# A change to a kernel

A Trainium2 kernel in Tile for eight cores. Each change is traced through the code before it is run; then its result is given, and at the end why.

## The inputs

From the reference program:

~~~python
D_MODEL = 1024
BATCH = 1
SEQ = 1024
DEPTH = 1
CHUNK = 64
EPS = 1e-6
RWKV_HEAD = 64
RWKV_HEADS = 8
RWKV_WIDTH = RWKV_HEADS * RWKV_HEAD
DECAY_LORA = 64
ICLR_LORA = 64
GATE_LORA = 128
GN_EPS = 64e-5
MLSTM_HEADS = 4
MLSTM_DK = 64
MLSTM_DV = 128
MLSTM_QK = MLSTM_HEADS * MLSTM_DK
MLSTM_WIDTH = MLSTM_HEADS * MLSTM_DV
CONV_WIDTH = 4
GATE_SOFTCAP = 15.0
MIX_WIDTH = RWKV_WIDTH + MLSTM_WIDTH
RWKV_COLS = 3 * RWKV_WIDTH + DECAY_LORA + ICLR_LORA + GATE_LORA
MLSTM_COLS = 2 * MLSTM_QK + 2 * MLSTM_WIDTH + 2 * MLSTM_HEADS
IN_COLS = RWKV_COLS + MLSTM_COLS
N_GROUPS = 4
EXPERTS_PER_GROUP = 8
N_EXPERTS = N_GROUPS * EXPERTS_PER_GROUP
TOP_K = 2
D_EXPERT = 256
kernel_name = 'hybrid_rwkv7_mlstm_hmoe_block'
~~~

The reference program's inputs, by name, type and shape, before any split over the cores:

~~~text
x: bfloat16 [1, 1024, 1024]
c: bfloat16 [1, 1024]
ada_w: bfloat16 [1, 1024, 6144]
ada_b: bfloat16 [1, 6144]
mix_norm_w: bfloat16 [1, 1024]
w_in: bfloat16 [1, 1024, 3336]
rwkv_mu: bfloat16 [1, 1792]
rwkv_w0: bfloat16 [1, 512]
rwkv_w_up: bfloat16 [1, 64, 512]
rwkv_a0: bfloat16 [1, 512]
rwkv_a_up: bfloat16 [1, 64, 512]
rwkv_g_up: bfloat16 [1, 128, 512]
rwkv_k_k: bfloat16 [1, 512]
rwkv_k_a: bfloat16 [1, 512]
rwkv_r_k: bfloat16 [1, 8, 64]
rwkv_gn_w: bfloat16 [1, 512]
rwkv_gn_b: bfloat16 [1, 512]
mlstm_conv_w: bfloat16 [1, 4, 512]
mlstm_conv_b: bfloat16 [1, 512]
mlstm_i_b: bfloat16 [1, 4]
mlstm_f_b: bfloat16 [1, 4]
mlstm_hn_w: bfloat16 [1, 512]
w_out: bfloat16 [1, 1024, 1024]
ffn_norm_w: bfloat16 [1, 1024]
moe_w_group: bfloat16 [1, 1024, 4]
moe_b_group: bfloat16 [1, 4]
moe_w_router: bfloat16 [1, 1024, 32]
moe_b_router: bfloat16 [1, 32]
moe_w_gate: bfloat16 [1, 32, 1024, 256]
moe_w_up: bfloat16 [1, 32, 1024, 256]
moe_w_down: bfloat16 [1, 32, 256, 1024]
final_norm_w: bfloat16 [1024]
~~~

## The kernel

This version passes the check below. Parts that the changes do not touch are left out, as marked.

~~~python
import concourse.bass as bass
from concourse import mybir
F32 = mybir.dt.float32
BF = mybir.dt.bfloat16
I32 = mybir.dt.uint32
FH = mybir.dt.float16
ALU = mybir.AluOpType
AF = mybir.ActivationFunctionType
AX = mybir.AxisListType
ALL = ("core_a", "core_b", "hbm")
GROUPS = [list(range(8))]
DECAY_C = 0.6065306597126334
# ... lines 13 to 32 left out
def exchange(tc, out_ap, in_ap, stream=None, **kw):
    with tc.collective(replica_groups=GROUPS, shared_outs=[out_ap],
                       shared_ins=[in_ap] if "reduce" in kw else [], sems=1, stream=stream) as cc:
        (recv,) = cc.sems
        inc = cc.remote_dma_broadcast_einops(out_ap, in_ap, remote_sem=recv, **kw)
        cc.wait_inc(recv, inc, acquire=[out_ap],
                    acquire_for_writing=[in_ap] if "reduce" in kw else [])
def kernel(tc, ins, outs):
    nc = tc.nc
    out = outs[0]
    pid = nc.partition_id()
    hid = pid // 2
    V, A, G, T, SP = nc.vector, nc.scalar, nc.gpsimd, nc.tensor, nc.sync
# ... lines 46 to 49 left out
    with tc.sbuf_pool(name="const", bufs=1) as cp, tc.sbuf_pool(name="mid", bufs=1) as mp, \
            tc.psum_pool(name="ps", bufs=8) as pp, \
            tc.tile_pool(name="dram", bufs=1, space=bass.MemoryType.DRAM) as dp:
        def ps(dt=F32, n=512):
            return pp.tile([128, n], dt, name="psb", tag="psb")
        def ct(shape, dt=F32, name=None, pool=cp):
            return pool.tile(shape, dt, name=name, tag=name)
        ms = tc.manual_schedule(engines={mybir.EngineType.PE, mybir.EngineType.DVE, mybir.EngineType.Activation})
        ms.__enter__()
        sA = tc.sbuf_pool(name="stA", bufs=1, side="right")
        ap_ = sA.__enter__()
        sE = tc.sbuf_pool(name="stE", bufs=1)
        ae_ = sE.__enter__()
        warm = ct([1, 2], F32, "warm")
        V.memset(warm[:], 0.0)
        A.activation(out=warm[:, 1:2], in_=warm[:, 0:1], func=AF.Tanh)
        rows = lambda ap: ap.rearrange("(j p) -> j p", p=128)
        prC = ct([8, 128], BF, "prC")
        SP.dma_start(out=prC[:], in_=rows(ins["c"][0, :]))
        adaw = ct([128, 8, 768], BF, "adaw", ae_)
        adaw_v = ins["ada_w"][0].rearrange("(j p) c -> p j c", p=128)
        for q in range(2):
# ... lines 72 to 85 stand in the diff
            SP.dma_start(out=prow[3 + i:4 + i, 0:64], in_=ins[n][0].unsqueeze(0))
        SP.dma_start(out=prow[7:8, 0:64], in_=ins["rwkv_r_k"][0])
        for i, n in enumerate(("rwkv_gn_w", "rwkv_gn_b", "mlstm_hn_w")):
            SP.dma_start(out=prow[8 + i:9 + i, 0:64], in_=ins[n][0].unsqueeze(0))
        SP.dma_start(out=prow[11:13, :], in_=rows(ins["rwkv_mu"][0, 1536:1792]))
        SP.dma_start(out=prow[13:17, :].rearrange("k (h c) -> k h c", h=2),
                    in_=ins["mlstm_conv_w"][0].rearrange("k (h c) -> k h c", h=2)[:, :, bass.ds(hid * 64, 64)])
        SP.dma_start(out=prow[17:18, :].rearrange("k (h c) -> k h c", h=2),
                    in_=ins["mlstm_conv_b"][0:1, :].rearrange("k (h c) -> k h c", h=2)[:, :, bass.ds(hid * 64, 64)])
        ifb_b = ct([8, 2], BF, "ifb_b")
        SP.dma_start(out=ifb_b[:, 0:1], in_=ins["mlstm_i_b"][0, bass.ds(hid, 1)].unsqueeze(0).to_broadcast([8, 1]))
        SP.dma_start(out=ifb_b[:, 1:2], in_=ins["mlstm_f_b"][0, bass.ds(hid, 1)].unsqueeze(0).to_broadcast([8, 1]))
        wa_b = ct([128, 64], BF, "wa_b")
        SP.dma_start(out=wa_b[0:64, :], in_=ins["rwkv_w_up"][0])
# ... lines 100 to 111 stand in the diff
        G.affine_select(out=ident[:], in_=ident[:], pattern=[[-1, 128]], compare_op=ALU.not_equal,
                        fill=1.0, base=0, channel_multiplier=1)
        identb = ct([128, 128], BF, "identb")
        V.tensor_copy(out=identb[:], in_=ident[:])
        ones = ct([128, 128], F32, "ones")
        V.memset(ones[:], 1.0)
        mhalf = ct([128, 16], F32, "mhalf")
        V.memset(mhalf[:], -0.5)
        bdo = ct([128, 128], F32, "bdo")
        V.memset(bdo[:], 0.0)
        V.memset(bdo[0:64, 0:64], 1.0)
        V.memset(bdo[64:128, 64:128], 1.0)
        mstr = ct([128, 2, 128], F32, "mstr")
        G.affine_select(out=mstr[:, 0, :], in_=bdo[:], pattern=[[1, 128]], compare_op=ALU.is_gt,
                        fill=0.0, base=0, channel_multiplier=-1)
        G.affine_select(out=mstr[:, 1, :], in_=bdo[:], pattern=[[1, 128]], compare_op=ALU.is_ge,
                        fill=0.0, base=0, channel_multiplier=-1)
        mones = ct([128, 128], FH, "mones")
        V.memset(mones[:], -1.0)
        ident16 = ct([128, 128], FH, "ident16")
        V.tensor_copy(out=ident16[:], in_=ident[:])
# ... lines 133 to 155 left out
        for q in range(2):
            V.tensor_copy(out=id64[64 * q:64 * q + 64, :], in_=ident[64 * q:64 * q + 64, 64 * q:64 * q + 64])
# ... lines 158 to 168 left out
        xTo = ct([128, 8, 128], BF, "xTo", ae_)
        xT = ct([128, 8, 1024], BF, "xT", ap_)
        rbo = ct([128, 128], F32, "rbo", ae_)
        rb = ct([128, 1024], F32, "rb", ap_)
        def rstd_of(src, tagp, n, eps, width, mp=None):
            junk = ct([128, 1024], F32, "sqj", mp)
            ss = ct([128, 1], F32, tagp + "ss")
            A.activation(out=junk[:, 0:width], in_=src, func=AF.Square, accum_out=ss[:])
            V.tensor_scalar(out=ss[:], in0=ss[:], scalar1=1.0 / n, scalar2=eps, op0=ALU.mult, op1=ALU.add)
            r = ct([128, 1], F32, tagp + "r")
            G.tensor_tensor(out=r[:], in0=ss[:], in1=mhalf[:, 0:1], op=ALU.pow)
            return r
        def x_T(R):
            pt = pp.tile([128, 1024], BF, name="psb", tag="psb")
            for j in range(8):
                T.transpose(pt[:, 128 * j:128 * j + 128],
                            xt[:, 128 * j:128 * j + 128] if R < 0 else xall[:, R, 128 * j:128 * j + 128], identb[:])
            pv = pt[:, :].rearrange("p (j t) -> p j t", j=8)
            dst = xTo[:] if R < 0 else xT[:, :, 128 * R:128 * R + 128]
            if R % 2 == 0:
# ... lines 189 to 205 stand in the diff
        V.tensor_copy(out=cc[:], in_=pA[:, 0:8])
        sg = ct([128, 8], F32, "sg")
        A.activation(out=sg[:], in_=cc[:], func=AF.Tanh, scale=0.5)
        sc = ct([128, 8], F32, "sc")
        V.tensor_scalar(out=sg[:], in0=sg[:], scalar1=0.5, scalar2=0.5, op0=ALU.mult, op1=ALU.add)
        V.tensor_mul(out=sc[:], in0=sg[:], in1=cc[:])
        def split3(dst, src, tagp):
            V.tensor_copy(out=dst[:, :, 0], in_=src)
            d1 = ct([128, 8], F32, tagp + "d1")
            V.tensor_tensor(out=d1[:], in0=src, in1=dst[:, :, 0], op=ALU.subtract)
            V.tensor_copy(out=dst[:, :, 1], in_=d1[:])
# ... lines 217 to 237 stand in the diff
        wse = wsend[:].rearrange("p (h two) f -> p h two f", two=2)
        V.tensor_copy(out=wsend[:, :, 0:64], in_=v8(0))
        V.tensor_copy(out=wsend[:, :, 64:128], in_=v8(512))
        A.copy(out=wsend[:, :, 128:192], in_=v8(1024))
        A.copy(out=wsend[:, :, 192:256], in_=v8(RW + 1024))
        h4 = lambda c0, n: wrows[:, c0:c0 + 4 * n].rearrange("p (h f) -> p h f", h=4)
        for two in range(2):
            V.tensor_copy(out=wse[:, :, two, 256:320], in_=h4(RW, 64))
            V.tensor_copy(out=wse[:, :, two, 320:384], in_=h4(RW + 256, 64))
            V.tensor_copy(out=wse[:, :, two, 512:514],
                          in_=wrows[:, RW + 1536:RW + 1544].rearrange("p (g h) -> p h g", g=2))
# ... lines 249 to 261 stand in the diff
        aT = ct([128, 2, 8], F32, "aT")
        for i, off in ((0, 8), (1, 32)):
            V.scalar_tensor_tensor(out=aT[:, i, :], in0=modf[:, off:off + 8], scalar=1.0, in1=pcA[:, 8 * i:8 + 8 * i],
                                   op0=ALU.add, op1=ALU.mult)
        sh3 = ct([128, 8, 3], BF, "sh3")
        split3(sh3, modf[:, 0:8], "sh")
        whi = ct([128, 8, 770], BF, "whi", ap_)
        wlo = ct([128, 8, 770], FH, "wlo", ap_)
        def split_w(src, s0, c0, n, js=range(8)):
            for j in js:
                A.activation(out=whi[:, j, c0:c0 + n], in_=src[:, j, s0:s0 + n], func=AF.Copy, scale=aT[:, 0, j:j + 1])
                V.scalar_tensor_tensor(out=wlo[:, j, c0:c0 + n], in0=src[:, j, s0:s0 + n], scalar=aT[:, 0, j:j + 1],
                                       in1=whi[:, j, c0:c0 + n], op0=ALU.mult, op1=ALU.subtract)
        split_w(wl, 0, 514, 256)
        pbB = ps()
        for j in range(8):
            st, sp_ = j == 0, j == 7
            T.matmul(pbB[0:3, 256:512], lhsT=sh3[:, j, :], rhs=wl[:, j, :], start=st, stop=sp_)
        brl = ct([3, 256], F32, "brl", ae_)
        V.tensor_copy(out=brl[:], in_=pbB[0:3, 256:512])
        pbc = ps()
        for i in range(2):
            T.matmul(pbc[:, i:i + 1], lhsT=brl[:, 128 * i:128 * i + 128], rhs=ones[0:3, 0:1], start=True, stop=True)
        lb = ct([128, 2], F32, "lb")
        V.tensor_copy(out=lb[:], in_=pbc[:, 0:2])
        lsend = ct([128, 2, 128], F32, "lsend", ae_)
        for i in range(2):
            p_ = ps()
            for j in range(8):
                for (w_, st, sp_) in ((whi, j == 0, False), (wlo, False, j == 7)):
                    T.matmul(p_[:, 0:128], lhsT=w_[:, j, 514 + 128 * i:642 + 128 * i], rhs=xTo[:, j, :], start=st, stop=sp_)
            V.tensor_tensor(out=lsend[:, i, :], in0=p_[:, 0:128], in1=rbo[:], op=ALU.mult)
            V.tensor_scalar(out=lsend[:, i, :], in0=lsend[:, i, :], scalar1=lb[:, i:i + 1], scalar2=None, op0=ALU.add)
# ... lines 295 to 303 stand in the diff
            pt = ps()
            for q in range(4):
                T.matmul(pt[:, 128 * q:128 * q + 128], lhsT=ones[:], rhs=dg[:, 4 * hh + q, :], start=True, stop=True)
            A.copy(out=rb[:, 512 * hh:512 * hh + 512], in_=pt[:])
        pad = {n: ct([128, 513], F32, "pad" + n, mp) for n in "rkv"}
        oraw = ct([128, 1024], F32, "oraw", mp)
        qraw = ct([128, 1027], F32, "qraw", mp)
        VG = ct([128, 8, 130], F32, "VG", mp)
        def proj(c0, hh):
            p_ = ps()
            for j in range(8):
                for (w_, st, sp_) in ((whi, j == 0, False), (wlo, False, j == 7)):
                    T.matmul(p_[:], lhsT=w_[:, j, c0:c0 + 128], rhs=xT[:, j, 512 * hh:512 * hh + 512], start=st, stop=sp_)
            return p_
        def fold(p_, base, t, hh):
            V.tensor_tensor(out=t[64 * hh:64 * hh + 64, 1:513], in0=p_[base:base + 64, :],
                            in1=rb[base:base + 64, 512 * hh:512 * hh + 512], op=ALU.mult)
        def edge(t, i):
            V.tensor_copy(out=t[0:64, 0:1], in_=nfb[0:64, i:i + 1])
            V.tensor_copy(out=t[64:128, 0:1], in_=t[0:64, 512:513])
        V.tensor_copy(out=prow[0:11, 64:128], in_=prow[0:11, 0:64])
        pP = pp.tile([128, 64], BF, name="psb", tag="psb")
        T.transpose(pP[:, 0:18], prow[:], identb[0:18, 0:18])
        pcol = ct([128, 18], F32, "pcol")
        V.tensor_copy(out=pcol[:], in_=pP[:, 0:18])
        pom = ct([128, 18], F32, "pom")
        V.tensor_scalar(out=pom[:], in0=pcol[:], scalar1=-1.0, scalar2=1.0, op0=ALU.mult, op1=ALU.add)
        col = lambda i: pcol[:, i:i + 1]
        om = lambda i: pom[:, i:i + 1]
        w0, a0, k_k, k_a, r_k, gn_w, gn_b, hn_w = (col(i) for i in range(3, 11))
        cvw = pcol[:, 13:18]
        ph = ct([128, 18], F32, "ph")
        V.tensor_scalar(out=ph[:], in0=pcol[:], scalar1=0.5, scalar2=None, op0=ALU.mult)
        w0h, a0h, kah, hnh = (ph[:, i:i + 1] for i in (3, 4, 6, 10))
        kao = ct([128, 1], F32, "kao")
        V.tensor_scalar(out=kao[:], in0=kah, scalar1=-1.0, scalar2=1.0, op0=ALU.mult, op1=ALU.add)
        ifb = ct([8, 2], F32, "ifb")
        V.tensor_scalar(out=ifb[:], in0=ifb_b[:], scalar1=1.0 / 15.0, scalar2=None, op0=ALU.mult)
        wa = ct([128, 64], F32, "wa")
# ... lines 343 to 353 stand in the diff
            T.matmul(pbA[0:3, 0:384], lhsT=sh3[:, j, :], rhs=wrecv[:, j, 0:384], start=st, stop=sp_)
        pbB = ps()
        for j in range(8):
            st, sp_ = j == 0, j == 7
            T.matmul(pbB[0:3, 0:130], lhsT=sh3[:, j, :], rhs=wrecv[:, j, 384:514], start=st, stop=sp_)
        brw = ct([3, 514], F32, "brw", ap_)
        A.copy(out=brw[:, 0:384], in_=pbA[0:3, 0:384])
        A.copy(out=brw[:, 384:514], in_=pbB[0:3, 0:130])
        pbc = ps()
        for i in range(3):
            for hf in range(2):
                T.matmul(pbc[64 * hf:64 * hf + 64, i:i + 1], lhsT=brw[:, 64 * i:64 * i + 64], rhs=ones[0:3, 0:1], start=True, stop=True)
        for i in range(2):
            T.matmul(pbc[:, 3 + i:4 + i], lhsT=brw[:, 128 + 128 * i:256 + 128 * i], rhs=ones[0:3, 0:1], start=True, stop=True)
        pbv = ps()
        T.matmul(pbv[:, 0:130], lhsT=ones[0:3, :], rhs=brw[:, 384:514], start=True, stop=True)
        fb = ct([128, 5], F32, "fb")
        V.tensor_copy(out=fb[:], in_=pbc[:, 0:5])
        nfb = ct([128, 5], F32, "nfb")
        V.tensor_scalar(out=nfb[:], in0=fb[:], scalar1=-1.0, scalar2=None, op0=ALU.mult)
        vmb = ct([128, 130], F32, "vmb")
        V.tensor_copy(out=vmb[:], in_=pbv[:, 0:130])
        cvb = ct([128, 2], F32, "cvb")
        V.tensor_reduce(out=cvb[:, 0:1], in_=cvw[:, 0:4], axis=AX.X, op=ALU.add)
        V.scalar_tensor_tensor(out=cvb[:, 1:2], in0=cvb[:, 0:1], scalar=fb[:, 4:5], in1=cvw[:, 4:5], op0=ALU.mult, op1=ALU.add)
        fbh = ct([128, 1], F32, "fbh")
        V.tensor_scalar(out=fbh[:], in0=fb[:, 3:4], scalar1=0.5, scalar2=None, op0=ALU.mult)
        def proj_vo():
            for hh in range(2):
                p_ = proj(128, hh)
                fold(p_, 0, pad["v"], hh)
                V.tensor_tensor(out=oraw[64:128, 512 * hh:512 * hh + 512], in0=p_[64:128, :],
                                in1=rb[64:128, 512 * hh:512 * hh + 512], op=ALU.mult)
                yield
            edge(pad["v"], 2)
        def proj_qk():
            for hh in range(2):
                p_ = proj(256, hh)
                V.tensor_tensor(out=qraw[:, 3 + 512 * hh:515 + 512 * hh], in0=p_[:], in1=rb[:, 512 * hh:512 * hh + 512],
                                op=ALU.mult)
                yield
            V.tensor_copy(out=qraw[:, 0:3], in_=nfb[:, 4:5].to_broadcast([128, 3]))
        def proj_vm():
            for R in range(8):
                p_ = ps()
                for j in range(8):
                    for (w_, st, sp_) in ((whi, j == 0, False), (wlo, False, j == 7)):
                        T.matmul(p_[:, 0:130], lhsT=xT[:, j, 128 * R:128 * R + 128], rhs=w_[:, j, 384:514], start=st, stop=sp_)
                V.scalar_tensor_tensor(out=VG[:, R, :], in0=p_[:, 0:130], scalar=mod[:, R, 6:7], in1=vmb[:],
                                       op0=ALU.mult, op1=ALU.add)
                yield
        def misc_a():
# ... lines 406 to 412 left out
            for half in range(2):
                G.dma_start(out=wout[64 * half:64 * half + 64, :, :],
                             in_=ins["w_out"][0, 512 * half:512 * half + 512, :].rearrange("(r p) d -> p r d", p=64))
            return wout
        wr = ct([128, 8, 36], BF, "wr")
        G.dma_start(out=wr[:, :, 0:4], in_=ins["moe_w_group"][0].rearrange("(j p) c -> p j c", p=128))
        G.dma_start(out=wr[:, :, 4:36], in_=ins["moe_w_router"][0].rearrange("(j p) c -> p j c", p=128))
        brow = ct([128, 36], BF, "brow")
        G.dma_start(out=brow[:, 0:4], in_=ins["moe_b_group"][0:1, :].to_broadcast([128, 4]))
        G.dma_start(out=brow[:, 4:36], in_=ins["moe_b_router"][0:1, :].to_broadcast([128, 32]))
        fwb = ct([128, 1024], BF, "fwb")
        G.dma_start(out=fwb[:], in_=ins["final_norm_w"][:].unsqueeze(0).to_broadcast([128, 1024]))
        def misc_b():
# ... lines 426 to 431 left out
            T.transpose(pmr[0:32, 0:128], mrw[:].rearrange("p a j -> p (a j)"), ident[:])
            mrt = ct([32, 128], F32, "mrt", ap_)
            A.copy(out=mrt[:], in_=pmr[0:32, 0:128])
            mdr = dp.tile([4, 1024], F32, name="mdr")
            SP.dma_start(out=mdr[:, :].rearrange("a (j p) -> (a j) p", p=128), in_=mrt[:])
            return mrw, mdr
        def late_rows():
# ... lines 439 to 441 left out
            SP.dma_start(out=gm[:], in_=mdr[0:2, :].unsqueeze(0).to_broadcast([128, 2, 1024]))
            SP.dma_start(out=shr[:], in_=mdr[2:3, :].to_broadcast([128, 1024]))
            SP.dma_start(out=gfr[:], in_=mdr[3:4, :].to_broadcast([128, 1024]))
# ... lines 445 to 460 left out
        SHARE = {"PTe": "at", "Pe": "bt", "Qe": "kt", "Qh": "bh", "P2": "kh", "Q2": "sq", "RHS": "lw", "SA": "lg", "DT32": "qsg", "UW": "shtmpf", "qtm": "shtmpf", "rkp": "sq", "PT": "sig", "WM": "cs",
                 "X": "csp", "D": "rn", "DT": "kkn", "AT16": "eGm", "yr": "eG", "kw": "kr", "yc0": "rr", "yc1": "km"}
# ... lines 463 to 465 left out
        S_ = {}
# ... lines 467 to 484 left out
        idb = ident[:].unsqueeze(1).to_broadcast([128, 8, 128])
        id16b = ident16[:].unsqueeze(1).to_broadcast([128, 8, 128])
        def rw_prep():
# ... lines 488 to 490 left out
            yield
# ... lines 492 to 497 left out
            yield
            kr = shift(pad["k"], 1, "kr")
            sq = xt_([128, 512], "sq")
            A.activation(out=sq[:], in_=kr[:], func=AF.Square, scale=k_k)
            sig = xt_([128, 512], "sig")
            A.activation(out=sig[:], in_=pw[:], func=AF.Tanh, bias=w0h, scale=0.5)
            V.tensor_scalar(out=sig[:], in0=sig[:], scalar1=0.5, scalar2=0.5, op0=ALU.mult, op1=ALU.add)
            at = xt_([128, 512], "at")
            A.activation(out=at[:], in_=pa[:], func=AF.Tanh, bias=a0h, scale=0.5)
            rr = shift(pad["r"], 0, "rr")
            yield
            pn = ps()
            T.matmul(pn[:], lhsT=bdo[:], rhs=sq[:], start=True, stop=True)
            rn = xt_([128, 512], "rn")
            V.tensor_scalar(out=rn[:], in0=pn[:], scalar1=1e-24, scalar2=None, op0=ALU.max)
            cs = xt_([128, 512], "cs")
            V.tensor_tensor_scan(out=cs[:], data0=rmask[:], data1=sig[:], initial=0.0, op0=ALU.mult, op1=ALU.add)
            csp = xt_([128, 512], "csp")
            V.tensor_tensor(out=csp[:], in0=cs[:], in1=sig[:], op=ALU.subtract)
            km = xt_([128, 512], "km")
            V.tensor_scalar(out=km[:], in0=at[:], scalar1=kah, scalar2=kao[:], op0=ALU.mult, op1=ALU.add)
# ... lines 519 to 535 stand in the diff
            V.scalar_tensor_tensor(out=kkn[:], in0=kr[:], scalar=k_k, in1=rn[:], op0=ALU.mult, op1=ALU.mult)
            eGm = xt_([128, 512], "eGm")
            A.activation(out=eGm[:], in_=cs[:], func=AF.Exp, scale=DECAY_C)
            A.activation(out=csp[:], in_=csp[:], func=AF.Exp, scale=-DECAY_C)
            eG = xt_([128, 512], "eG")
            A.activation(out=eG[:], in_=cs[:], func=AF.Exp, scale=-DECAY_C)
            KR = xt_([128, 4, 2, 128], "KR")
            bt = xt_([128, 512], "bt")
            V.scalar_tensor_tensor(out=bt[:], in0=at[:], scalar=1.0, in1=kkn[:], op0=ALU.add, op1=ALU.mult)
            V.scalar_tensor_tensor(out=bt[:], in0=bt[:], scalar=0.5, in1=eGm[:], op0=ALU.mult, op1=ALU.mult)
            V.tensor_tensor(out=KR[:, :, 0, :], in0=v4(kkn), in1=v4(csp), op=ALU.mult)
            V.tensor_tensor(out=KR[:, :, 1, :], in0=v4(rr), in1=v4(eG), op=ALU.mult)
            kt = xt_([128, 512], "kt")
            V.tensor_mul(out=kt[:], in0=km[:], in1=eGm[:])
            gC = c8(eG)[:, :, 63:64].to_broadcast([128, 8, 64])
            bh = xt_([128, 512], "bh")
            V.tensor_tensor(out=c8(bh), in0=c8(bt), in1=gC, op=ALU.mult)
            kh = xt_([128, 512], "kh")
            V.tensor_tensor(out=c8(kh), in0=c8(kt), in1=gC, op=ALU.mult)
            S_.update(locals())
            yield
# ... lines 557 to 569 left out
            S_.update(locals())
            yield
        def rw_main():
            KR, bt, kt, bh, kh, vr, dE, dEe = (S_[n] for n in ("KR", "bt", "kt", "bh", "kh", "vr", "dE", "dEe"))
# ... lines 574 to 577 left out
            for b in (0, 4, 1, 5, 2, 6, 3, 7):
# ... lines 579 to 588 left out
                for i, srct in enumerate((KR[P_, k, 0, :], bh[P_, C_], kh[P_, C_], vr[P_, C_])):
                    T.transpose(p3[:, 64 * i:64 * i + 64], srct, ident[P_, P_])
                A.copy(out=TM[:, b].rearrange("p i c -> p (i c)"), in_=p3[:, 0:256])
                yield
# ... lines 593 to 603 left out
            pd0 = pp.tile([128, 1024], FH, name="psb", tag="psb")
            for b in range(8):
                T.transpose(pd0[:, 128 * b:128 * b + 128], DT[:, b], ident16[:])
            A.copy(out=D[:].rearrange("p b t -> p (b t)"), in_=pd0[:])
            yield
# ... lines 609 to 615 left out
            for lv in range(1, 6):
# ... lines 617 to 619 left out
                for q in range(2):
# ... lines 621 to 624 left out
                    A.copy(out=fl(X, q), in_=px[:])
# ... lines 626 to 638 left out
                yield
# ... lines 640 to 643 left out
            for q in range(2):
# ... lines 645 to 648 left out
                A.copy(out=fl(SA, q), in_=px[:])
            yield
# ... lines 651 to 656 left out
            yield
# ... lines 658 to 663 left out
            yield
# ... lines 665 to 674 left out
            b3 = lambda p_: p_[:].rearrange("p (b c) -> p b c", c=64)
# ... lines 676 to 684 left out
            A.copy(out=Qe[O_], in_=b3(pq_)[O_])
            yield
# ... lines 687 to 696 left out
            for q in range(2):
                h_, s_ = slice(64 * q, 64 * q + 64), slice(4 * q, 4 * q + 4)
                A.copy(out=P2[h_, s_], in_=b3(p2a)[h_, s_])
                V.tensor_copy(out=Q2[h_, s_], in_=b3(p2b)[h_, s_])
            for q in range(2):
                h_, s_ = slice(64 * q, 64 * q + 64), slice(4 * q, 4 * q + 4)
                V.tensor_tensor(out=PTe[h_, s_], in0=dEe[h_, s_], in1=b3(pr_)[h_, s_], op=ALU.add)
                A.copy(out=Qh[h_, s_], in_=Qe[O_, s_])
            yield
# ... lines 706 to 711 left out
            S_.update(locals())
            yield
        def rw_chain():
            TM, UW, WM, AT, AK, P2, Q2, PTe, Qh, hr = (S_[n] for n in ("TM", "UW", "WM", "AT", "AK", "P2", "Q2", "PTe", "Qh", "hr"))
            S = xt_([128, 17, 64], "S")
            yr = xt_([128, 8, 64], "yr")
            V.memset(S[0:64, 0, :], 0.0)
# ... lines 719 to 721 left out
            S_.update(locals())
            for b in range(8):
                k = b % 4
                h_ = hr(b)
                if b < 7:
                    p1 = ps()
                    n_ = hr(b + 1)
                    T.matmul(p1[n_, 0:64], lhsT=P2[h_, b, :], rhs=S[h_, 2 * b, :], start=True, stop=True)
                    V.tensor_tensor(out=S[n_, 2 * b + 2, :], in0=Q2[h_, b, :], in1=p1[n_, 0:64], op=ALU.add)
                p1 = ps()
                T.matmul(p1[h_, 0:64], lhsT=PTe[h_, b, :], rhs=S[h_, 2 * b, :], start=True, stop=True)
                V.tensor_tensor(out=S[h_, 2 * b + 1, :], in0=Qh[h_, b, :], in1=p1[h_, 0:64], op=ALU.add)
# ... lines 734 to 736 left out
                A.copy(out=yr[:, b, :], in_=py[:, 0:64])
                yield
                p2 = ps()
                for cc_ in range(2):
                    T.matmul(p2[64 * cc_:64 * cc_ + 64, 0:64], lhsT=WM[h_, k, 64 * cc_:64 * cc_ + 64],
                             rhs=S[h_, 2 * b + cc_, :], start=True, stop=True)
# ... lines 743 to 745 left out
                yield
                if k == 3:
                    rs_half(mv[:, b - 3:b + 1, 1], grs[:, b - 3:b + 1], 64e-5, 1.0, "g%d" % (b // 4))
                    yield
# ... lines 750 to 758 left out
        def ml_prep():
# ... lines 760 to 763 left out
            for d in (1, 2, 3):
# ... lines 765 to 767 left out
                yield
            A.activation(out=qtm[:], in_=qk[:], func=AF.Tanh, scale=0.5)
            G.tensor_tensor(out=qtm[:], in0=qtm[:], in1=qk[:], op=ALU.mult)
            yield
            G.tensor_tensor(out=qk[:], in0=qtm[:], in1=qk[:], op=ALU.add)
            yield
            q8 = qk[0:64, :].rearrange("p (c t) -> p c t", t=128)
            kq = xt_([64, 8, 128], "kq")
            A.copy(out=kq[:].rearrange("p c t -> p (c t)"), in_=qk[64:128])
            S_["q8"], S_["kq"] = q8, kq
            yield
        def ml_gates():
            gp = ps()
            for g_ in range(2):
                T.transpose(gp[0:8, 128 * g_:128 * g_ + 128], VG[:, :, 128 + g_], ident[:])
            gates = xt_([8, 2, 128], "gates")
            for g_ in range(2):
                A.activation(out=gates[:, g_, :], in_=gp[0:8, 128 * g_:128 * g_ + 128], func=AF.Tanh,
                             scale=1.0 / 15.0, bias=ifb[:, g_:g_ + 1])
# ... lines 787 to 796 stand in the diff
        def ml_main():
            gates, q8, kq = S_["gates"], S_["q8"], S_["kq"]
            li = xt_([8, 128], "li")
            V.tensor_scalar(out=li[:], in0=gates[:, 0, :], scalar1=15.0, scalar2=None, op0=ALU.mult)
            lf = S_["lf"]
            V.tensor_scalar(out=lf[:], in0=lf[:], scalar1=-1.0, scalar2=None, op0=ALU.mult)
            gb = xt_([8, 2, 128], "gb")
            V.tensor_tensor_scan(out=gb[:, 0, :], data0=ones[0:8, :], data1=lf[:], initial=0.0, op0=ALU.mult, op1=ALU.add)
            V.tensor_tensor_scan(out=gb[:, 1, :], data0=lf[:], data1=li[:], initial=-1e30, op0=ALU.add, op1=ALU.max)
            yield
            pr = ps()
            for i in range(2):
                T.matmul(pr[0:1, 8 * i:8 * i + 8], lhsT=gb[:, i, 127:128], rhs=ident[0:8, 0:8], start=True, stop=True)
            grow = xt_([1, 4, 8], "grow")
            V.tensor_copy(out=grow[:, 0:2, :].rearrange("p a c -> p (a c)"), in_=pr[0:1, 0:16])
            V.memset(grow[:, 2, 0:1], 0.0)
            V.tensor_tensor_scan(out=grow[:, 3, :], data0=grow[:, 0, :], data1=grow[:, 1, :], initial=0.0,
                                 op0=ALU.add, op1=ALU.max)
            V.tensor_copy(out=grow[:, 2, 1:8], in_=grow[:, 3, 0:7])
# ... lines 816 to 818 left out
            yield
            pc = ps()
            for i in range(2):
                T.matmul(pc[0:8, i:i + 1], lhsT=grow[:, 2 + i, :], rhs=ones[0:1, 0:1], start=True, stop=True)
            T.matmul(pc[0:64, 8:16], lhsT=ones[0:1, 0:64], rhs=cwr[:], start=True, stop=True)
# ... lines 824 to 838 left out
            yield
            pq = ps()
            for i in range(3):
                T.transpose(pq[:, 8 * i:8 * i + 8], gq[:, 1 + i, :], ident[0:8, 0:8])
# ... lines 843 to 845 left out
            for q in range(2):
                pe = ps()
                T.matmul(pe[:], lhsT=ones[0:8, :], rhs=grx[:, 4 * q:4 * q + 4, :].rearrange("p c t -> p (c t)"), start=True, stop=False)
                T.matmul(pe[:], lhsT=gq[:, 4, :], rhs=sel[:, 4 * q:4 * q + 4, :].rearrange("p c t -> p (c t)"), start=False, stop=False)
                T.matmul(pe[:], lhsT=identb[:], rhs=cneg[:].rearrange("p c t -> p (c t)"), start=False, stop=True)
                A.activation(out=ex[:, 4 * q:4 * q + 4].rearrange("p c t -> p (c t)"), in_=pe[:], func=AF.Exp)
                yield
            kw = xt_([128, 8, 64], "kw")
            pk = ps()
            for c in range(8):
                T.transpose(pk[:, 64 * c:64 * c + 64], kq[:, c, :], ident[0:64, 0:64])
            V.tensor_tensor(out=kw[:], in0=pk[:].rearrange("p (c k) -> p c k", k=64),
                            in1=gT[:, 0, :].unsqueeze(2).to_broadcast([128, 8, 64]), op=ALU.mult)
            yield
            for q in range(2):
# ... lines 861 to 865 left out
                yield
# ... lines 867 to 876 left out
            def outp(c):
# ... lines 878 to 880 left out
                A.copy(out=num[:, c, :], in_=p5[:, 0:129])
# ... lines 882 to 884 left out
            S_["num"], S_["msc"] = num, msc
# ... lines 886 to 895 left out
            for c in range(8):
                if c < 7:
                    upd(c)
                yield
                outp(c)
                if c % 4 == 3:
                    fin(c // 4)
                yield
        def weave(*gens):
            gens = list(gens)
            while gens:
                for g in list(gens):
                    try:
                        next(g)
                    except StopIteration:
                        gens.remove(g)
        def chain(g1, g2, n):
            yield from g1
            for _ in range(n):
                yield next(g2, None)
        def run(g, n=100):
# ... lines 917 to 942 stand in the diff
        pools.append(mx2.__enter__())
        run(rp2)
        mlg = ml_main()
        rwm = rw_main()
        run(rwm, 2)
        lg = shift_full(lrecv[:, :, 1, :], 12, "lg")
        lgf = S_["lgf"] = lg[:].rearrange("p r t -> p (r t)")
        A.activation(out=lgf, in_=lgf, func=AF.Tanh, scale=0.5)
        G.tensor_scalar(out=lgf, in0=lgf, scalar1=0.5, scalar2=0.5, op0=ALU.mult, op1=ALU.add)
        pgt = ps()
        for hf in range(2):
            T.matmul(pgt[64 * hf:64 * hf + 64, :], lhsT=gu[:], rhs=S_["lgf"][:, 512 * hf:512 * hf + 512], start=True, stop=True)
        gt = S_["gt"] = xt_([128, 512], "gt")
        A.copy(out=gt[:], in_=pgt[:])
        rowgm, shr, gfr, wra, lrow = late_rows()
        ysend = ct([128, 8, 128], F32, "ysend", mp)
        mlp = ml_prep()
        weave(rwm, chain(mlp, mlg, 9))
        def assemble(q):
            gt, bon, osg, yr, mv, grs, num, msc = (S_[n] for n in ("gt", "bon", "osg", "yr", "mv", "grs", "num", "msc"))
# ... lines 963 to 965 left out
            for k in range(4):
# ... lines 967 to 971 left out
                T.transpose(p1[:, 128 * k:128 * k + 128], yn[:], ident[:])
# ... lines 973 to 994 left out
        exchange(tc, yrecv[:], ysend[:], rearrange="R p S f -> S p R f")
        yhi = ct([128, 8, 128], BF, "yhi", lp_)
        ylo = ct([128, 8, 128], FH, "ylo", lp_)
        A.copy(out=yhi[:], in_=yrecv[:])
        V.tensor_tensor(out=ylo[:], in0=yrecv[:], in1=yhi[:], op=ALU.subtract)
        V.tensor_copy(out=wgu[0:1, :, 0, 0:1], in_=yrecv[0:1, 0:4, 0:1])
        V.tensor_copy(out=wgu[0:1, :, 0, 256:257], in_=yrecv[0:1, 0:4, 0:1])
        V.tensor_copy(out=wdn[0:1, :, 0, 0:1], in_=yrecv[0:1, 0:4, 0:1])
        for e in range(4):
            SP.dma_start(out=wgu[:, e, :, 0:256], in_=ins["moe_w_gate"][0, e].rearrange("(j p) f -> p j f", p=128))
            SP.dma_start(out=wgu[:, e, :, 256:512], in_=ins["moe_w_up"][0, e].rearrange("(j p) f -> p j f", p=128))
            SP.dma_start(out=wdn[:, e, :, :], in_=ins["moe_w_down"][0, e].rearrange("(k p) d -> p k d", p=128))
# ... lines 1007 to 1010 left out
        for hh in range(2):
            pt = ps()
            for r in range(8):
                for (yx, st, sp_) in ((yhi, r == 0, False), (ylo, False, r == 7)):
                    T.matmul(pt[:], lhsT=yx[:, r, :], rhs=wout[:, r, 512 * hh:512 * hh + 512], start=st, stop=sp_)
            sl = slice(512 * hh, 512 * hh + 512)
            V.tensor_tensor(out=xm[:, sl], in0=rowgm[:, 0, sl], in1=pt[:], op=ALU.mult)
            V.tensor_tensor(out=xm[:, sl], in0=xm[:, sl], in1=xt[:, sl], op=ALU.add)
            A.activation(out=jnk[:, sl], in_=xm[:, sl], func=AF.Square, accum_out=ss2[:, hh:hh + 1])
            pt = ps()
            for q in range(4):
                T.transpose(pt[:, 128 * q:128 * q + 128], xm[:, 512 * hh + 128 * q:512 * hh + 128 * q + 128], ident[:])
            V.tensor_copy(out=xmT[:, 4 * hh:4 * hh + 2].rearrange("p j t -> p (j t)"), in_=pt[:, 0:256])
            A.copy(out=xmT[:, 4 * hh + 2:4 * hh + 4].rearrange("p j t -> p (j t)"), in_=pt[:, 256:512])
# ... lines 1025 to 1034 left out
        V.scalar_tensor_tensor(out=lgt[:], in0=pl[:, 0:36], scalar=r2, in1=lrow[:], op0=ALU.mult, op1=ALU.add)
        htok = ct([128, 1024], BF, "htok", lp_)
        V.scalar_tensor_tensor(out=jnk[:], in0=xm[:], scalar=r2, in1=rowgm[:, 1, :], op0=ALU.mult, op1=ALU.mult)
        V.tensor_tensor(out=htok[:], in0=jnk[:], in1=shr[:], op=ALU.add)
        hall = dp.tile([1024, 1024], BF, name="hall")
        exchange(tc, hall[:], htok[:], repeat="R p f -> S (R p) f")
        gmx = ct([128, 4], F32, "gmx")
        V.tensor_reduce(out=gmx[:, 0:1], in_=lgt[:, 0:4], axis=AX.X, op=ALU.max)
        V.tensor_scalar(out=gmx[:, 1:2], in0=gmx[:, 0:1], scalar1=-1.0, scalar2=None, op0=ALU.mult)
        gex = ct([128, 4], F32, "gex")
        A.activation(out=gex[:], in_=lgt[:, 0:4], func=AF.Exp, bias=gmx[:, 1:2], accum_out=gmx[:, 2:3])
        V.reciprocal(out=gmx[:, 3:4], in_=gmx[:, 2:3])
        goh = ct([128, 4], F32, "goh")
        V.tensor_scalar(out=goh[:], in0=lgt[:, 0:4], scalar1=gmx[:, 0:1], scalar2=None, op0=ALU.is_equal)
        gcum = ct([128, 4], F32, "gcum")
        V.tensor_tensor_scan(out=gcum[:], data0=ones[:, 0:4], data1=goh[:], initial=0.0, op0=ALU.mult, op1=ALU.add)
        V.tensor_scalar(out=gcum[:], in0=gcum[:], scalar1=1.0, scalar2=None, op0=ALU.is_equal)
        V.tensor_mul(out=goh[:], in0=goh[:], in1=gcum[:])
        el = ct([128, 4, 8], F32, "el")
        V.tensor_tensor(out=el[:], in0=lgt[:, 4:36].rearrange("p (g e) -> p g e", g=4),
                        in1=goh[:].unsqueeze(2).to_broadcast([128, 4, 8]), op=ALU.mult)
        selt = ct([128, 8], F32, "selt")
        V.tensor_reduce(out=selt[:], in_=el[:].rearrange("p g e -> p e g"), axis=AX.X, op=ALU.add)
        top = ct([128, 8], F32, "top")
        V.max(out=top[:], in_=selt[:])
# ... lines 1060 to 1062 left out
        V.tensor_scalar(out=oh[:, 0, :], in0=selt[:], scalar1=top[:, 0:1], scalar2=None, op0=ALU.is_equal)
        V.tensor_tensor_scan(out=cum[:], data0=ones[:, 0:8], data1=oh[:, 0, :], initial=0.0, op0=ALU.mult, op1=ALU.add)
        V.scalar_tensor_tensor(out=oh[:, 0, :], in0=cum[:], scalar=1.0, in1=oh[:, 0, :], op0=ALU.is_equal, op1=ALU.mult)
        V.tensor_scalar(out=rest[:], in0=oh[:, 0, :], scalar1=-1.0, scalar2=1.0, op0=ALU.mult, op1=ALU.add)
        V.scalar_tensor_tensor(out=oh[:, 1, :], in0=selt[:], scalar=top[:, 1:2], in1=rest[:], op0=ALU.is_equal, op1=ALU.mult)
        V.tensor_tensor_scan(out=cum[:], data0=ones[:, 0:8], data1=oh[:, 1, :], initial=0.0, op0=ALU.mult, op1=ALU.add)
        V.scalar_tensor_tensor(out=oh[:, 1, :], in0=cum[:], scalar=1.0, in1=oh[:, 1, :], op0=ALU.is_equal, op1=ALU.mult)
        tw = ct([128, 4], F32, "tw")
        V.tensor_tensor(out=tw[:, 0:1], in0=top[:, 1:2], in1=top[:, 0:1], op=ALU.subtract)
        A.activation(out=tw[:, 1:2], in_=tw[:, 0:1], func=AF.Exp)
        V.tensor_scalar(out=tw[:, 2:3], in0=tw[:, 1:2], scalar1=1.0, scalar2=None, op0=ALU.add)
        V.reciprocal(out=tw[:, 2:3], in_=tw[:, 2:3])
        V.scalar_tensor_tensor(out=tw[:, 2:3], in0=tw[:, 2:3], scalar=0.5, in1=gmx[:, 3:4], op0=ALU.mult, op1=ALU.mult)
        V.tensor_mul(out=tw[:, 3:4], in0=tw[:, 2:3], in1=tw[:, 1:2])
        wi = ct([128, 8], F32, "wi")
        V.tensor_scalar(out=wi[:], in0=oh[:, 0, :], scalar1=tw[:, 2:3], scalar2=None, op0=ALU.mult)
        V.scalar_tensor_tensor(out=wi[:], in0=oh[:, 1, :], scalar=tw[:, 3:4], in1=wi[:], op0=ALU.mult, op1=ALU.add)
        comb = ct([128, 4, 8], F32, "comb")
        V.tensor_tensor(out=comb[:], in0=goh[:].unsqueeze(2).to_broadcast([128, 4, 8]),
                        in1=wi[:].unsqueeze(1).to_broadcast([128, 4, 8]), op=ALU.mult)
        call = ct([128, 8, 4], F32, "call", lp_)
        exchange(tc, call[:], comb[:].rearrange("p g (h e) -> p (g h) e", h=2), rearrange="R p S f -> S p R f",
                 stream="b")
        m32 = ct([128, 8, 4], F32, "m32", lp_)
        V.tensor_scalar(out=m32[:], in0=call[:], scalar1=0.0, scalar2=None, op0=ALU.is_gt)
        mb = ct([128, 8, 4], BF, "mb", lp_)
        V.tensor_copy(out=mb[:], in_=m32[:])
# ... lines 1090 to 1094 left out
        V.tensor_copy(out=exb[:], in_=ex_[:])
# ... lines 1096 to 1101 left out
        V.scalar_tensor_tensor(out=posf, in0=ppos[:, 0:32], scalar=1.0, in1=m32[:].rearrange("p r e -> p (r e)"),
                               op0=ALU.add, op1=ALU.mult)
        V.tensor_scalar(out=posf, in0=posf, scalar1=-1.0, scalar2=None, op0=ALU.add)
        pos16 = ct([128, 4, 8], FH, "pos16", lp_)
        V.tensor_copy(out=pos16[:].rearrange("p e r -> p r e"), in_=pos[:])
        cmx = ct([128, 1], F32, "cmx", lp_)
        V.tensor_reduce(out=cmx[:], in_=ppos[:, 32:36], axis=AX.X, op=ALU.max)
        cnt = ct([128, 1], I32, "cnt", lp_)
        V.tensor_copy(out=cnt[:], in_=cmx[:])
        tk = ct([128, 8, 4, 4], FH, "tk", lp_)
        V.tensor_copy(out=tk[:, :, :, 0], in_=tid[:].unsqueeze(2).to_broadcast([128, 8, 4]))
        V.tensor_copy(out=tk[:, :, :, 1], in_=call[:])
        V.tensor_tensor(out=tk[:, :, :, 2], in0=call[:], in1=tk[:, :, :, 1], op=ALU.subtract)
        V.memset(tk[:, :, :, 3], 1.0)
        def chunk(ep):
            et = lambda shape, dt, n, e: ep.tile(shape, dt, name=n, tag="%s%d" % (n, e))
            xgs, cwts, igs = [], [], []
            for e in range(4):
# ... lines 1120 to 1135 left out
                G.indirect_dma_start(out=xg[:], out_offset=None, in_=hall[:, :],
                                     in_offset=bass.IndirectOffsetOnAxis(ap=ig[:, 0:1], axis=0))
                xgs.append(xg), cwts.append(cwt), igs.append(ig)
            def front(e):
                px = pp.tile([128, 1024], BF, name="psb", tag="psb")
                for j in range(8):
                    T.transpose(px[:, 128 * j:128 * j + 128], xgs[e][:, 128 * j:128 * j + 128], identb[:])
                xgT = ep.tile([128, 1024], BF, name="xgT", tag="xgT", bufs=3)
                V.tensor_copy(out=xgT[:, 0:512], in_=px[:, 0:512])
                A.copy(out=xgT[:, 512:1024], in_=px[:, 512:1024])
# ... lines 1146 to 1158 left out
            def down(e, ac):
# ... lines 1160 to 1169 left out
                G.indirect_dma_start(out=part[:, :], out_offset=bass.IndirectOffsetOnAxis(ap=igs[e][:, 1:2], axis=0),
# ... lines 1171 to 1173 left out
            for e in range(1, 4):
                if e < 3:
                    xs.append(front(e + 1))
                acs.append(gateup(e, xs[e]))
# ... lines 1178 to 1189 left out
        for hh in range(2):
            exchange(tc, y8[hh][:], part[0:1024, 512 * hh:512 * hh + 512], stream="c%d" % hh, rearrange="R (S p) f -> S p R f")
        for hh in range(2):
            sl = slice(512 * hh, 512 * hh + 512)
            pt = ps()
            for r in range(8):
                T.matmul(pt[:], lhsT=identb[:], rhs=y8[hh][:, r, :], start=(r == 0), stop=(r == 7))
            V.tensor_tensor(out=x2[:, sl], in0=gfr[:, sl], in1=pt[:], op=ALU.mult)
# ... lines 1198 to 1200 left out
        for hh in range(2):
# ... lines 1202 to 1205 left out
            exchange(tc, oall[:], ofin[:], stream="c%d" % hh, repeat="R p f -> S p R f")
            SP.dma_start(out=out[0].rearrange("(r p) d -> p r d", p=128)[:, :, sl], in_=oall[:])
# ... lines 1208 to 1211 left out
~~~

## The check

Each version is built for the chip and then run in the instruction-level simulator with its race detector on. The run must end, and the outputs must be finite and agree with the reference within bounds. A version can fail by a data race, a semaphore race, a deadlock, NaN or inf, wrong values, a read of memory that it has not written, or a refusal by the build. The simulator fills memory that was never written with NaN and refuses most reads of bytes that still belong to an earlier tile. Tile gives a tile its slot at its first write; tiles of one tag take their slots in the order in which the code first writes them, while other ready work may be reordered; a deadlock over slots is found when the kernel is built.

## Change 1, to the kernel above

~~~diff
--- before.py
+++ after.py
@@ -72,14 +72,18 @@
             SP.dma_start(out=adaw[:, 4 * q:4 * q + 4, :], in_=adaw_v[:, 4 * q:4 * q + 4, :])
         prA = ct([22, 128], BF, "prA")
         xt = ct([128, 1024], BF, "xt")
-        A.dma_start(out=xt[:], in_=ins["x"][0, bass.ds(pid * 128, 128), :])
         for i, n in enumerate(("mix_norm_w", "ffn_norm_w")):
             A.dma_start(out=prA[8 * i:8 + 8 * i, :], in_=rows(ins[n][0]))
         A.dma_start(out=prA[16:22, :], in_=rows(ins["ada_b"][0]))
+        A.dma_start(out=xt[:], in_=ins["x"][0, bass.ds(pid * 128, 128), :])
         wrows = ct([128, 3336], BF, "wrows", ae_)
         SP.dma_start(out=wrows[:], in_=ins["w_in"][0, bass.ds(pid * 128, 128), :])
         wl = ct([128, 8, 256], BF, "wl", ap_)
         SP.dma_start(out=wl[:], in_=ins["w_in"][0, :, 1536:1792].rearrange("(j p) c -> p j c", p=128))
+        xall = ct([128, 8, 1024], BF, "xall", ae_)
+        x_v = ins["x"][0].rearrange("(r p) d -> p r d", p=128)
+        for q in range(2):
+            SP.dma_start(out=xall[:, 2 * q:2 * q + 2, :], in_=x_v[:, 2 * q:2 * q + 2, :])
         prow = ct([18, 128], BF, "prow")
         SP.dma_start(out=prow[0:3, 0:64], in_=ins["rwkv_mu"][0, 0:1536].rearrange("(a c) -> a c", a=3)[:, bass.ds(pid * 64, 64)])
         for i, n in enumerate(("rwkv_w0", "rwkv_a0", "rwkv_k_k", "rwkv_k_a")):
@@ -100,12 +104,10 @@
         SP.dma_start(out=wa_b[64:128, :], in_=ins["rwkv_a_up"][0])
         gu_b = ct([128, 64], BF, "gu_b")
         SP.dma_start(out=gu_b[:], in_=ins["rwkv_g_up"][0])
-        xall = ct([128, 8, 1024], BF, "xall", ae_)
-        x_v = ins["x"][0].rearrange("(r p) d -> p r d", p=128)
         def load_x():
-            for q in range(4):
+            for q in range(2, 4):
                 V.tensor_copy(out=xall[0:1, 2 * q, 0:1], in_=wsend[0:1, 0, 0:1])
-            for q in range(4):
+            for q in range(2, 4):
                 SP.dma_start(out=xall[:, 2 * q:2 * q + 2, :], in_=x_v[:, 2 * q:2 * q + 2, :])
         ident = ct([128, 128], F32, "ident")
         G.memset(ident[:], 0.0)
@@ -189,17 +191,6 @@
                 V.tensor_copy(out=dst, in_=pv)
             else:
                 A.copy(out=dst, in_=pv)
-        x_T(-1)
-        r1 = rstd_of(xt[:], "r1", 1024.0, 1e-6, 1024, ae_)
-        dg = ct([128, 8, 128], F32, "dg", ap_)
-        V.tensor_scalar(out=dg[:, 0, :], in0=ident[:], scalar1=r1[:], scalar2=None, op0=ALU.mult)
-        pt = ps()
-        T.matmul(pt[:, 0:128], lhsT=ones[:], rhs=dg[:, 0, :], start=True, stop=True)
-        A.copy(out=rbo[:], in_=pt[:, 0:128])
-        pA = pp.tile([128, 64], BF, name="psb", tag="psb")
-        T.transpose(pA[:, 0:22], prA[:], identb[0:22, 0:22])
-        pcA = ct([128, 22], F32, "pcA")
-        V.tensor_copy(out=pcA[:], in_=pA[:, 0:22])
         pA = pp.tile([128, 64], BF, name="psb", tag="psb")
         T.transpose(pA[:, 0:8], prC[:], identb[0:8, 0:8])
         cc = ct([128, 8], F32, "cc")
@@ -217,21 +208,24 @@
             V.tensor_tensor(out=dst[:, :, 2], in0=d1[:], in1=dst[:, :, 1], op=ALU.subtract)
         sc3 = ct([128, 8, 3], BF, "sc3")
         split3(sc3, sc[:], "sc")
-        pm0, pm1 = ps(), ps()
-        for j in range(8):
-            T.matmul(pm0[0:3, :], lhsT=sc3[:, j, :], rhs=adaw[:, j, 0:512], start=(j == 0), stop=(j == 7))
-            T.matmul(pm1[0:3, 0:256], lhsT=sc3[:, j, :], rhs=adaw[:, j, 512:768], start=(j == 0), stop=(j == 7))
-        arow = ct([3, 768], F32, "arow", ae_)
-        V.tensor_copy(out=arow[:, 0:512], in_=pm0[0:3, :])
-        A.copy(out=arow[:, 512:768], in_=pm1[0:3, 0:256])
+        x_T(-1)
+        r1 = rstd_of(xt[:], "r1", 1024.0, 1e-6, 1024, ae_)
+        dg = ct([128, 8, 128], F32, "dg", ap_)
+        V.tensor_scalar(out=dg[:, 0, :], in0=ident[:], scalar1=r1[:], scalar2=None, op0=ALU.mult)
+        pt = ps()
+        T.matmul(pt[:, 0:128], lhsT=ones[:], rhs=dg[:, 0, :], start=True, stop=True)
+        A.copy(out=rbo[:], in_=pt[:, 0:128])
+        pA = pp.tile([128, 64], BF, name="psb", tag="psb")
+        T.transpose(pA[:, 0:22], prA[:], identb[0:22, 0:22])
+        pcA = ct([128, 22], F32, "pcA")
+        V.tensor_copy(out=pcA[:], in_=pA[:, 0:22])
         pmc = ps()
-        for i in range(6):
-            T.matmul(pmc[:, i:i + 1], lhsT=arow[:, 128 * i:128 * i + 128], rhs=ones[0:3, 0:1], start=True, stop=True)
-        modm = ct([128, 7], F32, "modm")
-        V.tensor_tensor(out=modm[:, 0:6], in0=pmc[:, 0:6], in1=pcA[:, 16:22], op=ALU.add)
-        V.tensor_copy(out=modm[:, 6:7], in_=r1[:])
-        mod = ct([128, 8, 7], F32, "mod")
-        exchange(tc, mod[:], modm[:], repeat="R p f -> S p R f")
+        pmv = pmc[:, 0:36].rearrange("p (h i c) -> p h i c", h=2, c=3)
+        for h in range(2):
+            for i in range(6):
+                for j in range(4 * h, 4 * h + 4):
+                    T.matmul(pmv[:, h, i, :], lhsT=adaw[:, j, 128 * i:128 * i + 128], rhs=sc3[:, j, :],
+                             start=(j == 4 * h), stop=(j == 4 * h + 3))
         RW = 1792
         wsend = ct([128, 8, 514], BF, "wsend", ae_)
         v8 = lambda c0: wrows[:, c0:c0 + 512].rearrange("p (s f) -> p s f", s=8)
@@ -249,13 +243,19 @@
         vm4 = h4(RW + 512, 128)
         A.copy(out=wse[:, :, 0, 384:512], in_=vm4)
         V.tensor_copy(out=wse[:, :, 1, 384:448], in_=vm4[:, :, 64:128])
+        modm = ct([128, 7], F32, "modm")
+        V.tensor_reduce(out=modm[:, 0:6], in_=pmv.rearrange("p h i c -> p i h c"), axis=AX.XY, op=ALU.add)
+        V.tensor_tensor(out=modm[:, 0:6], in0=modm[:, 0:6], in1=pcA[:, 16:22], op=ALU.add)
+        V.tensor_copy(out=modm[:, 6:7], in_=r1[:])
+        mod = ct([128, 8, 7], F32, "mod")
+        exchange(tc, mod[:], modm[:], repeat="R p f -> S p R f")
         V.tensor_copy(out=wse[:, :, 1, 448:512], in_=vm4[:, :, 0:64])
         wrecv = ct([128, 8, 514], BF, "wrecv", ap_)
         exchange(tc, wrecv[:], wsend[:], stream="b", rearrange="R p S f -> S p R f")
         load_x()
         part = dp.tile([1152, 1024], BF, name="part")
-        x_T(0)
-        x_T(1)
+        for R in range(4):
+            x_T(R)
         modt = ct([128, 48], F32, "modt")
         V.tensor_copy(out=modt[:].rearrange("p (r f) -> p r f", r=8), in_=mod[:, :, 0:6])
         modf = modt[:]
@@ -295,9 +295,7 @@
         lrecv = ct([128, 8, 2, 128], F32, "lrecv", mp)
         exchange(tc, lrecv[:].rearrange("p r i t -> p r (i t)"), lsend[:].rearrange("p i t -> p (i t)"),
                  repeat="R p f -> S p R f")
-        for R in range(2, 8):
-            x_T(R)
-            split_w(wrecv, 0, 0, 128, {2: (0,), 3: (1,), 4: (2, 3), 5: (4, 5), 6: (6,), 7: (7,)}[R])
+        split_w(wrecv, 0, 0, 128)
         for R in range(8):
             G.tensor_scalar(out=dg[:, R, :], in0=ident[:], scalar1=mod[:, R, 6:7], scalar2=None, op0=ALU.mult)
         for hh in range(2):
@@ -343,11 +341,14 @@
         V.tensor_copy(out=wa[:], in_=wa_b[:])
         gu = ct([128, 64], F32, "gu")
         V.tensor_copy(out=gu[:], in_=gu_b[:])
-        split_w(wrecv, 128, 128, 128)
+        split_w(wrecv, 384, 384, 130)
+        prk = [proj(0, 0)]
+        for R in range(4, 8):
+            x_T(R)
+        prk.append(proj(0, 1))
         for hh in range(2):
-            p_ = proj(0, hh)
-            fold(p_, 0, pad["r"], hh)
-            fold(p_, 64, pad["k"], hh)
+            fold(prk[hh], 0, pad["r"], hh)
+            fold(prk[hh], 64, pad["k"], hh)
         pbA = ps()
         for j in range(8):
             st, sp_ = j == 0, j == 7
@@ -519,17 +520,20 @@
             V.tensor_mul(out=km[:], in0=km[:], in1=kr[:])
             rkp = xt_([128, 512], "rkp")
             V.scalar_tensor_tensor(out=rkp[:], in0=rr[:], scalar=r_k, in1=km[:], op0=ALU.mult, op1=ALU.mult)
+            S_.update(locals())
             yield
             pb = ps()
             T.matmul(pb[:], lhsT=bdo[:], rhs=rkp[:], start=True, stop=True)
+            yield
             vr = shift(pad["v"], 2, "vr")
             bon = xt_([128, 512], "bon")
             V.tensor_tensor(out=bon[:], in0=vr[:], in1=pb[:], op=ALU.mult)
             S_.update(locals())
             yield
         def rw_prep2():
-            kr, rr, vr, at, cs, csp, km, rn = (S_[n] for n in ("kr", "rr", "vr", "at", "cs", "csp", "km", "rn"))
+            kr, rr, at, cs, csp, km, rn = (S_[n] for n in ("kr", "rr", "at", "cs", "csp", "km", "rn"))
             A.activation(out=rn[:], in_=rn[:], func=AF.Ln)
+            ml_ln()
             A.activation(out=rn[:], in_=rn[:], func=AF.Exp, scale=-0.5)
             yield
             kkn = xt_([128, 512], "kkn")
@@ -787,10 +791,11 @@
             V.memset(VG[:, :, 128:129], 1.0)
             lf = xt_([8, 128], "lf")
             A.activation(out=lf[:], in_=gates[:, 1, :], func=AF.Exp, scale=-15.0)
+            S_["gates"], S_["lf"] = gates, lf
+        def ml_osg():
             osg = S_["osg"] = xt_([128, 1024], "osg")
             A.activation(out=osg[64:128], in_=oraw[64:128, :], func=AF.Tanh, bias=fbh[64:128, :], scale=0.5)
             G.tensor_scalar(out=osg[64:128], in0=osg[64:128], scalar1=1.0, scalar2=None, op0=ALU.add)
-            S_["gates"], S_["lf"] = gates, lf
         def ml_ln():
             lf = S_["lf"]
             A.activation(out=lf[:], in_=lf[:], func=AF.Ln, bias=1.0)
@@ -917,26 +922,27 @@
             for _ in range(n):
                 next(g, None)
         rp, pvo, pvm, pqk, rp2 = rw_prep(), proj_vo(), proj_vm(), proj_qk(), rw_prep2()
-        run(pvo, 1)
         edge(pad["r"], 0)
         edge(pad["k"], 1)
-        split_w(wrecv, 384, 384, 130)
+        run(rp, 1)
+        split_w(wrecv, 128, 128, 128)
+        run(pvm, 2)
         run(rp, 2)
         wout = misc_a()
+        run(pvm, 3)
         run(rp, 1)
-        run(pvo)
-        run(rp, 1)
+        run(pvm)
+        ml_gates()
+        run(rp2, 1)
+        run(pvo, 1)
         split_w(wrecv, 256, 256, 128)
-        run(pvm, 2)
         run(rp, 1)
         run(rp2, 1)
-        run(pvm, 4)
-        run(rp2, 1)
-        run(pvm)
+        run(pvo)
+        run(rp)
+        ml_osg()
+        run(pqk)
         mrw, mdr = misc_b()
-        ml_gates()
-        run(pqk)
-        ml_ln()
         ms.__exit__(None, None, None)
         sA.__exit__(None, None, None)
         mx2 = tc.sbuf_pool(name="mix2", bufs=1, reuse_waits="tile", side="right")
~~~

### Trace

1. The hunks in order.
 - Loads: the `xt` DMA moves behind the `prA` DMAs on the Activation queue; `xall` and `x_v` move up, and rows 0 to 3 load at once.
 - `load_x` keeps only q = 2, 3.
 - The `x_T(-1)`, `r1`, `dg`, `rbo`, `pcA` block moves behind `split3(sc3, ...)`.
 - `pm0`, `pm1`, `arow` go; `pmc` now takes 36 columns.
 - `modm` and the `mod` exchange move between the `wsend` copies; `x_T(0..3)` come before `modt`.
 - `split_w(wrecv, 0, 0, 128)` becomes one call; `x_T(4..7)` run between two projections held in `prk`.
 - `rw_prep` gains an `S_.update` and a yield; `rw_prep2` drops `vr` and calls `ml_ln()`; `ml_osg` is split off; the driver is reordered.

2. Loads. Does anything read `xt` or `prA` before its DMA? `x_T(-1)`, `rstd_of(xt[:]...)` and the `prA` transpose all come later in the code and touch those same tiles, so Tile orders them. `xall` rows 0 to 3 come from `for q in range(2): SP.dma_start(out=xall[:, 2 * q:2 * q + 2, :]`, that is rows 0-1 and 2-3. `load_x` covers q=2 (rows 4-5) and q=3 (rows 6-7), each preceded by a one-element copy from `wsend`, which is written by then. All eight rows have a writer. `xall` sits in `ae_` as before; `arow` (3072 bytes) leaves that pool, so space shrinks.

3. The moved block. What between its old and new places needs it? `prC`, `cc`, `sg`, `sc`, `sc3` use `identb` and their own tiles only. `pcA` is first read at `modm` and `aT`, `r1` at `modm`, `rbo` at `lsend`, and `dg` as a whole after the `mod` exchange. All are later. Reusing the name `pA` is harmless: `cc` is copied out of the first `pA` before the name is rebound.

4. The new `pmc` matmuls. `adaw[:, j, 128*i:128*i+128]` is [128,128] BF stationary and `sc3[:, j, :]` is [128,3] BF moving, so the output is [128,3] fp32, which matches `pmv[:, h, i, :]`. Column start is 18h+3i. First group h=0, i=0: j=0..3 into columns 0-2, start at 0, stop at 3. Middle, h=0, i=5: columns 15-17. Last, h=1, i=5: j=4..7 into columns 33-35. That fills 36 columns, 144 bytes, in one bank.

5. Do twelve starts in one bank destroy each other's sums? The Trainium skill's PSUM page says a start clears written bits over the bank and the quadrants, not data, and harms only a group still open. With j innermost, each group makes its four matmuls before the next starts. TensorE matmuls complete in program order. Earlier sums keep their data and nothing more is added to them.

6. The reduction. `pmv.rearrange("p h i c -> p i h c")` has shape [128,6,2,3], steps 3, 18, 1; `AX.XY` folds h and c and leaves [128,6]. Only the 36 written columns are read. VectorE may read PSUM, and this is its one PSUM input; the output is F32 in SBUF. The value is the sum over both j halves and the three split parts, which is what `arow` and `ones[0:3]` gave, with output feature 128i+p on partition p. The `pcA[:, 16:22]` bias is then added from SBUF.

7. Exchange of `mod`. `modm` columns 0-5 come from the reduce and add, column 6 from `r1`, all before the `exchange`. The copy into `wse[:, :, 1, 448:512]` now follows this exchange but still precedes the `wrecv` exchange. Can the in-order VectorE stall for ever? The reduce needs PE, which needs `adaw` (DMA) and `sc3` (earlier VectorE work). PE's preceding `dg` matmul needs `r1` from GpSimd, fed by the earlier `ss`. There is no backward edge. The order mod, wrecv, lrecv of the collectives is unchanged and the same on every core.

8. x transposes and projections. `x_T(0..3)` fill `xT` columns 0-511 before `proj(0, 0)`, which reads `0:512`. `x_T(4)`..`x_T(7)` fill 512-1023 before `proj(0, 1)`. Both need `whi`/`wlo` columns 0-127, written for all j by `split_w(wrecv, 0, 0, 128)`. Could `stE` have been closed before `x_T(4)` reads `xall`? Lines 304 to 342 are all printed, and no exit of `sE` stands there or in the hunks around them; the exit lies further down.

9. PSUM slots around `prk`. `prk[0]` is held over four `x_T` tiles and `prk[1]`: six tiles against eight slots. Each `x_T` tile is drained by a VectorE or ScalarE copy that depends only on its transposes, and both `fold` pairs precede `pbA`. No first write waits on a reader that stands behind it. `fold` needs `rb`, written before.

10. Weight columns. Columns 384-513 are split before `prk`, hence before `run(pvm, 2)`; 128-255 before `run(pvo, 1)`; 256-383 before `run(pqk)`. `vmb`, `fbh` and `nfb` are written before the driver. Every reader of `xT`, `whi` and `wlo` in the driver stands ahead of `sA.__exit__`.

11. `rw_prep` by sections: (1) and (2) are largely left out, (3) `kr`..`rr`, (4) `pn`..`rkp`, (5) the `pb` matmul, (6) `vr`, `bon`. Driver: run 1 gives (1); run 2 gives (2), (3); run 1 gives (4), which ends in `S_.update(locals())`. `rw_prep2` then unpacks `kr, rr, at, cs, csp, km, rn`, all bound by (3) and (4). Next run 1 gives (5), and after `run(pvo)` the final `run(rp)` gives (6). So `pad["v"]` is complete, with its `edge`, before `vr`. `edge` on `r` and `k` precedes everything.

12. Does early `rw_prep2` overwrite something (5) or (6) reads? It changes `rn` and `csp` in place. Section (5) reads `rkp`, section (6) `vr` and `pb`. `rkp` shares tag `sq`; the last reader of `sq` is the `pn` matmul in (4), before the `rkp` write, and `Q2` comes only in `rw_main`. `pb` is held over one remaining `pvo` projection, two banks. No conflict.

13. Is `vr` missing anywhere? The printed part of `rw_prep2` no longer uses it. `rw_main` takes it from `S_`, set by the final update in (6). Lines 557 to 569 are left out and might name it; nothing printed shows that. The late update rebinds the shared names to the same tiles, so `KR`, `bt` and the rest survive.

14. mLSTM parts. `run(pvm, 2)`, `run(pvm, 3)`, `run(pvm)` make all eight R before `ml_gates` transposes `VG[:, :, 128 + g_]`; its memset of column 128 follows those transposes. `lf` is in `S_` before `rw_prep2` calls `ml_ln()`, and the driver's own call is gone, so Ln runs once, with `lf` = exp(...) ready. `ml_osg` reads `oraw[64:128]` after `run(pvo)` wrote both halves. `rw_prep2` makes two sections before `mx2` opens, as before.

15. Weighing. No printed line shows an unwritten read, a stranded slot or an altered sum. The riskiest new access is the twelve-group bank `pmc` read by the XY reduce; `start=(j == 4 * h), stop=(j == 4 * h + 3)` with j innermost closes it. The residual risk is the left-out lines of `rw_prep2` and of the pool set-up. The forecast is a pass.

Verdict before the run: it passes the check (chance of passing: 86 in 100).

### Result

The version passed the check.

## Why change 1 passed

A near version read memory that it had not written, or went out of bounds:

~~~text
concourse.bass_interp.WorkerFailure: Worker process crashed during simulation: 1 (exit code 1), 2 (exit code 1), 3 (exit code 1), 4 (exit code 1), 5 (exit code 1), 6 (exit code 1), 7 (exit code 1), 8 (exit code 1)
Worker 1 raised RuntimeError: Attempt to read data for sbuf tensor oraw_520 (id: 67) accessed memory that's uninitialized
(The other workers' errors are in this exception's `raised`, and on stderr.)
~~~

From that version to this one:

~~~diff
--- before.py
+++ after.py
@@ -792,8 +792,9 @@
             lf = xt_([8, 128], "lf")
             A.activation(out=lf[:], in_=gates[:, 1, :], func=AF.Exp, scale=-15.0)
+            S_["gates"], S_["lf"] = gates, lf
+        def ml_osg():
             osg = S_["osg"] = xt_([128, 1024], "osg")
             A.activation(out=osg[64:128], in_=oraw[64:128, :], func=AF.Tanh, bias=fbh[64:128, :], scale=0.5)
             G.tensor_scalar(out=osg[64:128], in0=osg[64:128], scalar1=1.0, scalar2=None, op0=ALU.add)
-            S_["gates"], S_["lf"] = gates, lf
         def ml_ln():
             lf = S_["lf"]
@@ -940,4 +941,5 @@
         run(pvo)
         run(rp)
+        ml_osg()
         run(pqk)
         mrw, mdr = misc_b()
~~~

The delicate spot is the moved gate call. The driver now runs `ml_gates()` before `run(pvo, 1)`, so no section of `proj_vo` has run at that point. In the printed lines `oraw[64:128, ...]` is written only in `proj_vo`, 512 columns per `hh`, and both halves are complete only after `run(pvo)`.

In the near version the line `A.activation(out=osg[64:128], in_=oraw[64:128, :], func=AF.Tanh, ...)` still stood in `ml_gates`. It therefore read all 1024 columns before any write. The message names `oraw_520` as uninitialized, and that activation is the only printed reader of `oraw`. The two versions differ only by splitting out `ml_osg` and calling it after `run(pvo)` and `run(rp)`.

The rule comes from the message and the check: a read of unwritten memory such as this activation's is refused. Tile derives order from the accesses as the code issues them, so a later write cannot feed an earlier read. In the first kernel `ml_gates()` came after `run(pvo)`, which protected the same line.

What stays early in `ml_gates` needs only `VG`, complete after 2 + 3 + 3 sections of `pvm`, and the earlier constants `ident` and `ifb`. Hence `lf` is ready for `ml_ln()` in `rw_prep2`.

On a chip. No chip run of this version is shown, and a pass in the simulator leaves that open.

The trace in hindsight. Step 14 decided it: "`ml_osg` reads `oraw[64:128]` after `run(pvo)` wrote both halves". That is the line whose absence failed the near version, though step 15 ranked `pmc` as riskier.

Step 3 is false where it puts the first read of "`r1` at `modm`": the first read is `scalar1=r1[:]` for `dg[:, 0, :]`, inside the moved block, after `r1` is written. Nothing turned on it. The other counts recompute: 36 columns, 144 bytes, six `ps` tiles, eight `R`.

Step 8 could show from printed lines that no exit of `sE` stands between the old and the new place of `x_T(4)`; only its last clause, where the exit does stand, is not printed. Step 13 rested on left-out lines: the rest of `rw_prep2` is not printed. The pass settles for the simulator that `xall` was still readable and that no unseen line needed an unbound `vr`.

To carry over. When a helper is called earlier in a reordered driver, check each buffer it reads against the generator sections already run; here one of its reads needed sections that came later, and had to be split off.
